# A change to a kernel

A Trainium2 kernel in raw Bass. Each change is traced through the code before it is run; then its result is given, and at the end why.

## The inputs

From the reference program:

~~~python
D_MODEL = 1024
BATCH = 1
SEQ = 512
DEPTH = 1
GRID_W = 64
CTX_LEN = 256
DN_HEADS = 4
DN_DK = 128
DN_DV = 128
DN_QK = DN_HEADS * DN_DK
DN_WIDTH = DN_HEADS * DN_DV
DN_CONV_DIM = 2 * DN_QK + DN_WIDTH
SHORT_CONV = 7
CHUNK = 64
CF_CH = 512
CF_K = 31
D_MIX = DN_WIDTH + CF_CH
OFF_Z = DN_CONV_DIM
OFF_BA = OFF_Z + DN_WIDTH
OFF_CF = OFF_BA + 4 * DN_HEADS
D_IN = OFF_CF + 2 * CF_CH
N_EXPERTS = 64
TOP_K = 6
N_GROUPS = 8
TOPK_GROUPS = 4
D_EXPERT = 256
D_SHARED = 256
ROUTED_SCALE = 2.5
MOE_BLOCK = 128
EPS = 1e-6
DEPTH_2 = 2
N_MIXERS = 2
N_RWKV = (DEPTH_2 + N_MIXERS - 1) // N_MIXERS
N_MLA = DEPTH_2 // N_MIXERS
NORM_EPS = 1e-6
RWKV_HEAD = 64
RWKV_HEADS = D_MODEL // RWKV_HEAD
DECAY_LORA = 64
ICLR_LORA = 64
GN_EPS = 64e-5
N_DIR = 2
MLA_HEADS = 16
QK_NOPE = 64
QK_ROPE = 32
V_HEAD = 64
Q_LORA = 384
KV_LORA = 256
MLA_GATE = MLA_HEADS * V_HEAD
MLA_IN = Q_LORA + KV_LORA + QK_ROPE + MLA_GATE
ROPE_THETA = 10000.0
Q_BLOCK = 128
_drawn_inputs = setup_inputs
def setup_inputs(seed=0):
    out = dict(first_inputs(seed))
    for name, value in second_inputs(seed + 1).items():
        if name != "x":
            out[name + "_2"] = value
    return out
def setup_inputs(seed=0):
    import zlib
    import numpy as np
    out = dict(_drawn_inputs(seed))
    spreads = {}
    factors = {'ctx': 3.147,
     'c_ctx': 4.871,
     'g_mix': 3.051,
     'dn_norm_g': 3.258,
     'cf_ln_g': 3.809,
     'cf_ln_b': 4.56,
     'g_final': 2.72,
     'norm_g_2': 3.564,
     'rwkv_w1_2': 8.0,
     'rwkv_w2_2': 8.0,
     'rwkv_a0_2': 8.0,
     'rwkv_k_k_2': 3.235,
     'rwkv_k_a_2': 3.672,
     'rwkv_lnx_g_2': 7.849,
     'rwkv_lnx_b_2': 8.0,
     'mla_q_norm_g_2': 8.0,
     'mla_w_qb_2': 3.534,
     'mla_kv_norm_g_2': 8.0}
    for name, (base, spread) in spreads.items():
        noise = np.random.default_rng([zlib.crc32(name.encode()), seed]).standard_normal(out[name].shape)
        drawn = base * np.exp(spread * noise) if base else spread * noise
        out[name] = jnp.asarray(drawn.astype(out[name].dtype))
    for name, factor in factors.items():
        out[name] = (out[name] * factor).astype(out[name].dtype)
    return out
~~~

## The kernel

This version passes the check below. Parts that the changes do not touch are left out, as marked.

~~~python
from contextlib import ExitStack, contextmanager
import concourse.bass as bass
from concourse import mybir
F32 = mybir.dt.float32
ALU = mybir.AluOpType
ACT = mybir.ActivationFunctionType
AX = mybir.AxisListType
P = 128
D = 1024
KD = D // P
TC, TX = 256, 512
NT = (TC + TX) // P
JC = TC // P
JX = TX // P
TT = TC + TX
# ... lines 16 to 25 left out
NE = 64
# ... lines 27 to 38 left out
def phase(nc, names, before=None, later=None):
# ... lines 40 to 63 left out
    def wait(self, back=0):
# ... lines 65 to 76 left out
RC = 32
# ... lines 78 to 85 left out
def constants():
# ... lines 87 to 126 left out
    for d in range(2):
        for level in range(LEVELS):
            b = 1 << level
            m = (s_ // b == t_ // b + 1) & (s_ // (2 * b) == t_ // (2 * b))
            if d:
                m = m.T
# ... lines 133 to 138 left out
    cos, sin = np.cos(ang.astype(np.float32)).T, np.sin(ang.astype(np.float32)).T
# ... lines 140 to 162 left out
    def __init__(self, K, S, buf, items, banks, ring=None):
        self.K, self.S, self.items, self.N = K, S, items, len(items)
# ... lines 165 to 333 left out
def norm_turn(K, tiles, gain, shift, known, ahead=None, room=()):
# ... lines 335 to 503 left out
def between(K, I, vecs, C, Ktok, Vtok, ba, G):
# ... lines 505 to 508 left out
    with ExitStack() as c, phase(nc, names) as (block, S):
        buf = lambda name, shape: c.enter_context(sbuf(nc, name, shape, F32))
        M = Stream(K, S, buf, [(vecs[0], I["w_mod"][0], I["b_mod"][0], n) for n in (10, 11)], (4, 5))
        sel = buf("row_selector", [2, 2, P])
# ... lines 513 to 518 left out
        both = by_tile(H1).unsqueeze(1).broadcast_to([P, 2, NT, H1])
# ... lines 520 to 528 left out
        def _(pool):
            broadcast_rows(pool, sel, (S["sel_a"], S["sel_set"]))
            M.add_bias(pool)
        @block.tensor
        def _(pe):
# ... lines 534 to 561 left out
            for h in range(2):
                pe.matmul(K.bank[h][:, :], sel[:, 0, :], M.row[0:2, h * 512:(h + 1) * 512], start=True, stop=True)\
# ... lines 564 to 643 left out
def broadcast_rows(pool, sel, sems):
    pool.memset(sel[:, :, :], 1.0).then_inc(sems[0], 1)
    pool.wait_ge(sems[0], 1)
    pool.affine_select(out=sel[:, :, :], in_=sel[:, :, :], compare_op=ALU.is_equal, fill=0.0, base=0,
                       pattern=[[-1, 2], [0, P]], channel_multiplier=1).then_inc(sems[1], 1)
def conformer(K, I, vecs, cfa, cfs, cfT):
# ... lines 650 to 652 left out
    with ExitStack() as c, phase(nc, names) as (block, S):
        buf = lambda name, shape: c.enter_context(sbuf(nc, name, shape, F32))
        M = Stream(K, S, buf, [(vecs[0], I["w_mod"][0], I["b_mod"][0], n) for n in range(4, 10)], (4, 5))
        sel = buf("row_selector", [2, 2, P])
# ... lines 657 to 700 left out
        def _(pool):
            broadcast_rows(pool, sel, (S["sel_a"], S["sel_set"]))
            M.add_bias(pool)
        @block.tensor
        def _(pe):
# ... lines 706 to 717 left out
            for h in range(2):
                pe.wait_ge(S["m_row"], h + 1)
                pe.matmul(K.bank[2 + h][:, :], sel[:, 0, :], M.row[0:2, h * 512:(h + 1) * 512], start=True, stop=True)\
# ... lines 721 to 925 left out
def delta_states(K, Ktok, Vtok, G, O, St, LT, IT, QE, lane_out):
# ... lines 927 to 931 left out
    with ExitStack() as c, phase(nc, names) as (block, S):
# ... lines 933 to 1081 left out
        def _(dve):
# ... lines 1083 to 1087 left out
            def crossed(i, d, level):
# ... lines 1089 to 1093 left out
                dve.tensor_tensor(Y[:, d], four(K.bank[(B_ if level == low else A_)[d]]), K.cross[d][level], ALU.mult)\
# ... lines 1095 to 1145 left out
def output_projection(K, srcT, w, gates, tiles, first_col, L, wb, delta=None, final=None):
# ... lines 1147 to 1291 left out
def router(K, I, wt, kept, R, rw, bias, mods, Wb, shared):
    nc, M = K.nc, mods.M
    with ExitStack() as c, phase(nc, "mm_done sig_done v_step", R, mods.H) as (block, S):
        buf = lambda name, shape: c.enter_context(sbuf(nc, "rt_" + name, shape, F32))
        kp = kept
        sc, sel, eq, run = (buf(n, [P, JX, NE]) for n in ("scores", "sel", "eq", "run"))
# ... lines 1298 to 1343 left out
        def _(dve):
# ... lines 1345 to 1348 left out
            step(dve.tensor_tensor(sel[:, :, :], sc[:, :, :], bias[:, :].unsqueeze(1).broadcast_to([P, JX, NE]), ALU.add))
            n = NE // GROUPS
            for j in range(JX):
                for g in range(GROUPS):
                    step.put(dve.max(top2[:, j * GROUPS + g, :], sel[:, j, g * n:(g + 1) * n]))
# ... lines 1354 to 1358 left out
            for g in range(GROUPS):
                part = sel[:, :, g * n:(g + 1) * n]
                step.put(dve.tensor_tensor(part, part, geq[:, :, g:g + 1].broadcast_to([P, JX, n]), ALU.add))
            step.wait()
            pick(dve, step, sel[:, :, :], kp[:, :, :], 6, NE, (top, eq[:, :, :], cnt, run[:, :, :], zero))
# ... lines 1364 to 1693 left out
def all_experts(K, B, idx, to_row, h_rows, ys, order, src, G):
# ... lines 1695 to 1698 left out
    with phase(nc, names, G) as (block, S):
# ... lines 1700 to 1703 left out
        T = N + 1
# ... lines 1705 to 1717 left out
        def _(pool):
# ... lines 1719 to 1731 left out
            for t in range(N):
                if t + RING_H < T:
                    gather(t + RING_H)
                scatter(t)
            for s in range(RING_H):
                pool.wait_ge(got[s], 16 * len(range(s, T, RING_H)))
# ... lines 1738 to 2056 left out
                mods.request(I, sp)
            norm_turn(K, range(JC, NT), K.mods[:, 1, 0, :, :], K.mods[:, 1, 1, :, :], K.inv,
                      ahead=ahead, room=[Wb[:, 0, :, :].rearrange("p w n -> p (w n)")[:, n * D:(n + 1) * D] for n in range(JX)])
            router(K, I, wt, kept, R, rw, bias, mods, Wb, shared)
        dispatch(K, wt, kept, w_of, extra, order, h_rows, idx, to_row, Wb, src, acc, mods, K.next_mods,
                 scratch["gate_rows"], steps, Hg, G)
        with ExitStack() as c2:
            yb = sb("slot_out", [P, RING_Y, D], F32, c2)
            XT = spare[:, JX * D:].rearrange("p (s k t) -> p s k t", s=RING_X, k=KD)
            act_, sg = sb("slot_act", [P, 2, DE], F32, c2), sb("slot_silu", [P, 2, DE], F32, c2)
            aT = sb("slot_act_t", [P, 2, 2, P], F32, c2)
            cols = sb("slot_cols", [P, AT_ONCE], U32, c2)
            B = (Wb, Hg, XT, act_, aT, sg, yb)
            owner = lambda u: src(nc.values_load(extra[0:1, bass.ds(u + 1, 1)], engines=(mybir.EngineType.SP,),
                                                 min_val=0, max_val=NE - 1))
            in_use = nc.values_load(extra[0:1, 0:1], min_val=0, max_val=FURTHER)
            all_experts(K, B, idx, to_row, h_rows, ys, order, src, G)
            with nc.Fori(0, FURTHER // 4) as v:
                with nc.If(in_use > v * 4):
                    further_experts(K, B, cols, idx, to_row, h_rows, ys, v * 2 + PASSES,
                                    [owner(v * 4 + n) for n in range(4)])
        combine(K, I, acc, ys, w_of, Wb[:, :, :, :].rearrange("p s w n -> p (s w n)"), K.inv)
V_, GATE_, N_RW = 0, 1, 2
DECAY = float(2.718281828459045 ** -0.5)
HEADS_SEMS = "w1_in wr0 wr1 w20 w21"
def low_rank_in(E):
    return E[:, :, :, :, :].rearrange("p d n c t -> p (d n c t)")[:, 0:2 * KD * 2 * LORA]\
        .rearrange("p (a k r) -> p a k r", a=2, k=KD)
def load_rk(I, sp, H, wr, w2, ct):
    s = ct % 2
    w_of = lambda n: I["rwkv_w_in_2"][0, n].rearrange("(k p) n -> p k n", p=P)
    for n in range(2):
        sp.dma_start(wr[:, s, :].rearrange("p (a k n) -> p a k n", a=2, k=KD)[:, n, :, :],
                     w_of(n)[:, :, ct * P:(ct + 1) * P]).then_inc(H[f"wr{s}"], 16)
    for n, w in enumerate((I["rwkv_w2_2"], I["rwkv_a2_2"])):
        sp.dma_start(w2[:, s, n, :], w[0].rearrange("d r n -> (d r) n")[:, ct * P:(ct + 1) * P]).then_inc(H[f"w2{s}"], 16)
def load_heads(I, sp, H, E, wr, w2):
    for a, w in enumerate((I["rwkv_w1_2"], I["rwkv_a1_2"])):
        for d in range(2):
            sp.dma_start(low_rank_in(E)[:, a, :, d * LORA:(d + 1) * LORA], w[0, d].rearrange("(k p) r -> p k r", p=P))\
                .then_inc(H["w1_in"], 16)
    load_rk(I, sp, H, wr, w2, 0)
def rwkv_heads(K, I, rw, fm, lane_in, lane_out, Dg, bonus, tokens, H, E, wr, w2):
    nc = K.nc
    CH, CT, NC = P // RC, KD, TT // RC
    SEGS = ((0, 512), (512, TT))
    names = ("x_out edges xx_sum xx_done lerped lerp_k par_in par_mm par_out rst_set ones_set sel_set lora_mm lora_out "
             "k_mm k_out kk_out sq_out hs_mm ss_out rt_out rn_out w_mm s_out scan g_out e_out a_mm a_out v t_out "
             "r_mm r_out f_ab f_all fm_st d_out x_mm x_out2 b_mm b_out l_st "
             "wv0 wv1 wv2 wg0 wg1 p_mm p_out st0 st1 st2 st3 lane_ld0 lane_ld1 lm_in entered lane_step diag_set lane_done lane_st0 lane_st1")
    with ExitStack() as c, phase(nc, names, H) as (block, S):
        buf = lambda name, shape: c.enter_context(sbuf(nc, "rh_" + name, shape, F32))
        xx, lerp = buf("xx", [P, KD, TT]), buf("lerp", [P, 2, KD, TT])
        tw, ta = buf("tw", [P, TT]), buf("ta", [P, TT])
        SQ = T = buf("sq", [P, TT])
        spare = K.const[:, CROSS_COL:CROSS_COL + 2 * TT]
        Kb, KK = spare[:, 0:TT], spare[:, TT:2 * TT]
        SG, A = buf("sig", [P, 2, TT]), buf("a", [P, 2, TT])
        sums, C = buf("sums", [P, TT]), buf("upto", [P, NC, RC + 1])
        rows, par, sel = buf("rows", [7 * KD, P]), buf("cols", [P, 7, KD]), buf("sel", [P, KD, 2])
        flat = lambda t: t[:, :, :].rearrange("p a n -> p (a n)")
        R = flat(K.gate)[:, 0:TT]
        rst = flat(K.gate)[:, 2 * TT:2 * TT + TT // 2]
        LC = flat(K.gate)[:, TT:2 * TT].rearrange("p (q n t) -> p q n t", q=2, t=RC)
        F = flat(K.X).rearrange("p (d a t) -> p d a t", d=2, a=4)
        w1 = low_rank_in(E)
        stage = flat(xx)[:, 0:2048].rearrange("p (s n) -> p s n", s=4)
        lanes_at = lambda n: flat(K.hT)[:, n * RC * RC:(n + 1) * RC * RC].rearrange("p (s t) -> p s t", t=RC)
        lin, wk, lm = (lanes_at(0), lanes_at(1)), (lanes_at(2), lanes_at(3)), lanes_at(4)
        pr = [flat(K.hT)[:, 5 * RC * RC + n * RC * RC // 4:5 * RC * RC + (n + 1) * RC * RC // 4] for n in range(2)]
        done = flat(xx)[:, 2048:2048 + 2 * RC * RC].rearrange("p (n s t) -> p n s t", n=2, t=RC)
        units = [(i, d, SCAN_TILES[d][i]) for i in range(NT) for d in range(2)]
        chunks = lambda t: t.rearrange("p (c t) -> p c t", t=RC)
        own = (slice(1, RC + 1), slice(0, RC))
        before = (slice(0, RC), slice(1, RC + 1))
        st, lane_st = (S["st0"], S["st1"], S["st2"], S["st3"]), (S["lane_st0"], S["lane_st1"])
        wr_in, w2_in, lane_ld = (S["wr0"], S["wr1"]), (S["w20"], S["w21"]), (S["lane_ld0"], S["lane_ld1"])
        W0, A0, KK_P, KA_P, RK_P = 0, 2, 4, 5, 6
        rk_w = lambda s: wr[:, s, :].rearrange("p (a k n) -> p a k n", a=2, k=KD)
        slot_w = lambda s: wr[:, s, :].rearrange("p (k n) -> p k n", k=KD)
# ... lines 2137 to 2142 stand in the diff
        late += [(1, GATE_, c0, 512, w, j) for c0, w in ((0, both_w), (512, f_w)) for j in range(NT)]
        @block.sync
        def _(sp):
            def store_features(ct):
                sp.wait_ge(S["f_all"], ct + 1)
                for n, (i, d, j) in enumerate(units):
                    sp.dma_start(fm[n][:, :, ct * P:(ct + 1) * P].rearrange("a p t -> p a t"),
                                 F[:, d, :, j * P:(j + 1) * P]).then_inc(S["fm_st"], 16)
            def store_cross(ct):
                sp.wait_ge(S["x_out2"], 2 * (ct + 1))
                for q in range(2):
                    sp.dma_start(lane_in.rearrange("n (h c) (s t) -> h (c s) n t", c=CH, t=RC)[2 * ct + q],
                                 LC[:, q, :, :]).then_inc(S["l_st"], 16)
            def load_lanes(i):
                if i >= 2:
                    sp.wait_ge(S["entered"], 2 * (i - 1))
                sp.dma_start(lin[i % 2], lane_in[2 * i:2 * i + 2].rearrange("u l (s t) -> (u l) s t", t=RC))\
                    .then_inc(lane_ld[i % 2], 16)
            def store_lanes(i):
                sp.wait_ge(S["lane_done"], 2 * (i + 1))
                sp.dma_start(lane_out[2 * i:2 * i + 2].rearrange("u l (s t) -> (u l) s t", t=RC), done[:, i % 2])\
                    .then_inc(lane_st[i % 2], 16)
            sp.dma_start(tokens.rearrange("(j p) n -> p j n", p=P), K.X[:, :, :]).then_inc(S["x_out"], 16)
            vecs = [I["rwkv_w0_2"][0, 0], I["rwkv_w0_2"][0, 1], I["rwkv_a0_2"][0, 0], I["rwkv_a0_2"][0, 1],
                    I["rwkv_k_k_2"][0], I["rwkv_k_a_2"][0], I["rwkv_r_k_2"][0].rearrange("h n -> (h n)")]
            for n, v in enumerate(vecs):
                sp.dma_start(rows[n * KD:(n + 1) * KD, :], v.rearrange("(k p) -> k p", p=P)).then_inc(S["par_in"], 16)
            load_rk(I, sp, H, wr, w2, 1)
            for ct in range(CT):
                if ct:
                    store_features(ct - 1)
                    store_cross(ct - 1)
                sp.wait_ge(S["k_mm"], 2 * (ct + 1))
                sp.wait_ge(S["a_mm"], ct + 1)
                sp.wait_ge(S["r_mm"], 2 * (ct + 1))
                if ct + 2 < CT:
                    load_rk(I, sp, H, wr, w2, ct + 2)
                else:
                    s = ct % 2
                    sp.dma_start(slot_w(s), w_of(2)[:, :, s * 256:(s + 1) * 256]).then_inc(S[f"wv{s}"], 16)
            store_features(CT - 1)
            sp.wait_ge(S["fm_st"], 16 * 2 * NT * CT)
            sp.wait_ge(S["x_mm"], CT)
            sp.dma_start(f_w, w_of(2)[:, :, 512:D]).then_inc(S["wv2"], 16)
            store_cross(CT - 1)
            sp.wait_ge(S["l_st"], 16 * 2 * CT)
            sp.wait_ge(S["lerped"], 6)
            sp.dma_start(lm, I["consts"][:, LANE_COL:LANE_COL + RC * RC].rearrange("p (s t) -> p s t", t=RC))\
                .then_inc(S["lm_in"], 16)
            load_lanes(0)
            load_lanes(1)
            sp.wait_ge(S["p_mm"], 2 * NT)
            sp.dma_start(both_w, w_of(3)[:, :, 0:512]).then_inc(S["wg0"], 16)
            load_lanes(2)
            load_lanes(3)
            store_lanes(0)
            store_lanes(1)
            sp.wait_ge(S["p_mm"], 3 * NT)
            sp.dma_start(f_w, w_of(3)[:, :, 512:D]).then_inc(S["wg1"], 16)
            load_lanes(4)
            load_lanes(5)
            for i in range(2, NT):
                store_lanes(i)
            for n in range(2):
                sp.wait_ge(lane_st[n], 16 * NT // 2)
        @block.tensor
        def _(pe):
            def heads_of_two(ct, part):
                s = ct % 2
                if part == "k":
                    pe.wait_ge(wr_in[s], 32 * (ct // 2 + 1))
# ... lines 2214 to 2219 stand in the diff
                        for k in range(KD):
                            mm = pe.matmul(K.bank[b][:, 0:t1 - t0], rk_w(s)[:, 1, k, :], lerp[:, 0, k, t0:t1],
                                           start=(k == 0), stop=(k == KD - 1))
                        mm.then_inc(S["k_mm"], 1)
                elif part == "hs":
                    pe.wait_ge(S["sq_out"], ct + 1)
                    if ct:
                        pe.wait_ge(S["ss_out"], 2 * ct)
                        pe.wait_ge(S["r_out"], 2 * ct)
                    for b, (t0, t1) in ((7, SEGS[0]), (3, SEGS[1])):
                        at = 256 * (b == 3)
                        mm = pe.matmul(K.bank[b][:, at:at + t1 - t0], K.const[:, MIX_COL + 4:SLOT_COL], SQ[:, t0:t1],
                                       start=True, stop=True)
                    mm.then_inc(S["hs_mm"], 1)
                elif part in ("w", "a"):
                    n = int(part == "a")
                    if n:
                        pe.wait_ge(S["s_out"], 4 * (ct + 1))
# ... lines 2238 to 2246 stand in the diff
                            ks = slice(d * LORA, (d + 1) * LORA)
                            out = low_rank_at(d, seg)
                            mm = pe.matmul(out, w2[ks, s, n, :], low[ks, t0:t1], start=True, stop=True)
                    mm.then_inc(S["w_mm"] if n == 0 else S["a_mm"], 1)
                else:
# ... lines 2252 to 2257 stand in the diff
                    for k in range(KD):
                        mm = pe.matmul(K.bank[2 + seg][:, 0:t1 - t0], rk_w(s)[:, 0, k, :], lerp[:, 1, k, t0:t1],
                                       start=(k == 0), stop=(k == KD - 1))
                    mm.then_inc(S["r_mm"], 1)
# ... lines 2262 to 2278 stand in the diff
            for a in range(2):
                if a:
                    pe.wait_ge(S["lerped"], 1 + a)
                for k in range(KD):
                    if a == 0:
                        pe.wait_ge(S["lerp_k"], k + 1)
                    for b, (t0, t1) in enumerate(SEGS):
                        mm = pe.matmul(K.bank[4 + 2 * a + b][:, 0:t1 - t0], w1[:, a, k, :], lerp[:, a, k, t0:t1],
                                       start=(k == 0), stop=(k == KD - 1))
                        if k == KD - 1:
                            mm.then_inc(S["lora_mm"], 1)
                if a == 0:
                    pe.wait_ge(S["par_in"], 16 * 7)
                    pe.transpose(K.bank[0][:, 0:7 * KD], rows[:, :], K.ident[0:7 * KD, 0:7 * KD]).then_inc(S["par_mm"], 1)
            pe.wait_ge(S["par_out"], 1)
            pe.wait_ge(S["sel_set"], 2)
            pe.wait_ge(S["lora_out"], 4)
            for ct in range(CT):
                if ct == 0:
# ... lines 2298 to 2316 stand in the diff
                if u == 2:
                    pe.wait_ge(S["r_out"], 2 * CT)
                if u >= 4:
                    pe.wait_ge(S["p_out"], u - 3)
                for k in range(KD):
                    mm = pe.matmul(K.bank[u % 4][:, 0:cols], lerp[:, n, k, j * P:(j + 1) * P], w[:, k, :],
                                   start=(k == 0), stop=(k == KD - 1))
# ... lines 2324 to 2329 stand in the diff
                act.wait_ge(S["x_mm"], ct + 1)
# ... lines 2331 to 2341 stand in the diff
                    for seg, (t0, t1) in enumerate(SEGS):
                        src = low_rank_at(d, seg)
                        act.activation(dst[:, d, t0:t1], src, ACT.Sigmoid, bias=par[:, base + d, ct:ct + 1])\
                            .then_inc(out, 1)
            for a in range(2):
                for b, (t0, t1) in enumerate(SEGS):
                    act.wait_ge(S["lora_mm"], 2 * a + b + 1)
                    act.activation((tw, ta)[a][:, t0:t1], K.bank[4 + 2 * a + b][:, 0:t1 - t0],
                                   (ACT.Tanh, ACT.Copy)[a]).then_inc(S["lora_out"], 1)
            act.wait_ge(S["par_out"], 1)
            for ct in range(CT):
                if ct:
                    act.wait_ge(S["f_ab"], 4 * ct)
                for seg, (t0, t1) in enumerate(SEGS):
                    act.wait_ge(S["k_mm"], 2 * ct + seg + 1)
                    src = K.bank[seg][:, 0:t1 - t0]
# ... lines 2358 to 2364 stand in the diff
                    act.wait_ge(S["f_all"], ct)
                    act.wait_ge(S["t_out"], ct)
                sigmoids(ct, SG, W0, S["w_mm"], S["s_out"])
                act.wait_ge(S["ss_out"], 2 * (ct + 1))
                act.activation(SQ[:, :], SQ[:, :], ACT.Sqrt).then_inc(S["rt_out"], 1)
                for d in range(2):
                    act.wait_ge(S["g_out"], 2 * ct + d + 1)
                    if ct:
                        act.wait_ge(S["d_out"], 2 * ct)
                    for n, sign in enumerate((1.0, -1.0)):
                        dst, src = (E[:, 1, n, :, 1:RC + 1], chunks(sums[:, :])) if d else (E[:, 0, n, :, :], C[:, :, :])
                        act.activation(dst, src, ACT.Exp, scale=sign * DECAY).then_inc(S["e_out"], 1)
# ... lines 2377 to 2382 stand in the diff
            def store(u):
                n, a, c0, cols, w, j = late[u]
                act.wait_ge(S["p_out"], u + 1)
                act.dma_start(rw[a, j * P:(j + 1) * P, c0:c0 + cols], stage[:, u % 4, 0:cols]).then_inc(st[u % 4], 16)
            for u, (n, a, c0, cols, w, j) in enumerate(late):
                act.wait_ge(S["p_mm"], u + 1)
                if u >= 4:
                    act.wait_ge(st[u % 4], 16 * (u // 4))
                act.activation(stage[:, u % 4, 0:cols], K.bank[u % 4][:, 0:cols], ACT.Silu if n else ACT.Copy)\
                    .then_inc(S["p_out"], 1)
                if u:
# ... lines 2394 to 2399 stand in the diff
        @block.gpsimd
        def _(pool):
            pool.memset(sel[:, :, :], 0.0).then_inc(S["rst_set"], 1)
            pool.memset(rst[:, :], 1.0).then_inc(S["rst_set"], 1)
            pool.wait_ge(S["rst_set"], 2)
            pool.memset(chunks(rst)[:, :, 0:1], 0.0).then_inc(S["rst_set"], 1)
            pool.wait_ge(S["lora_mm"], 4)
            for n in range(2):
                pool.memset(E[:, 1, n, :, 0:1], 1.0).then_inc(S["ones_set"], 1)
            for ct in range(CT):
                for d in range(2):
                    pool.wait_ge(S["e_out"], 4 * ct + 2 * d + 2)
                    at = RC * d
                    pool.tensor_copy(Dg[:, d, ct, :].unsqueeze(2), E[:, d, 1, :, at:at + 1]).then_inc(S["d_out"], 1)
            pool.wait_ge(S["d_out"], 2 * CT)
        @block.vector
        def _(dve):
            step = Chain(dve, S["v"])
            lane = Chain(dve, S["lane_step"])
            h = K.hT
            def mix(n, mu, slot):
                for k in range(KD):
                    ins = dve.scalar_tensor_tensor(out=lerp[:, slot, k, :], in0=xx[:, k, :],
                                                   scalar=K.colC[:, mu * KD + k:mu * KD + k + 1], in1=h[:, k, :],
                                                   op0=ALU.mult, op1=ALU.add)
                ins.then_inc(S["lerped"], 1)
            for t0, t1 in ((0, TC), (TC, TT)):
                dve.tensor_copy(xx[:, :, t0:t0 + 1], h[:, :, t0 + 1:t0 + 2])
                dve.tensor_copy(xx[:, :, t1 - 1:t1], h[:, :, t1 - 2:t1 - 1]).then_inc(S["edges"], 1)
            dve.wait_ge(S["edges"], 2)
            for k in range(KD):
                for t0, t1 in ((0, TC), (TC, TT)):
                    dve.tensor_tensor(xx[:, k, t0 + 1:t1 - 1], h[:, k, t0:t1 - 2], h[:, k, t0 + 2:t1], ALU.add)\
                        .then_inc(S["xx_sum"], 1)
                dve.wait_ge(S["xx_sum"], 2 * k + 2)
                dve.scalar_tensor_tensor(out=xx[:, k, :], in0=xx[:, k, :], scalar=0.5, in1=h[:, k, :],
                                         op0=ALU.mult, op1=ALU.subtract).then_inc(S["xx_done"], 1)
                dve.wait_ge(S["xx_done"], k + 1)
                dve.scalar_tensor_tensor(out=lerp[:, 0, k, :], in0=xx[:, k, :], scalar=K.colC[:, 4 * KD + k:4 * KD + k + 1],
                                         in1=h[:, k, :], op0=ALU.mult, op1=ALU.add).then_inc(S["lerp_k"], 1)
            dve.sem_inc(S["lerped"], 1)
            mix(1, 5, 1)
            dve.wait_ge(S["par_mm"], 1)
            dve.tensor_copy(par[:, :, :], K.bank[0][:, 0:7 * KD].rearrange("p (n k) -> p n k", k=KD)).then_inc(S["par_out"], 1)
            dve.wait_ge(S["par_out"], 1)
            dve.wait_ge(S["rst_set"], 3)
            for q in range(2):
                r = slice(q * HD, (q + 1) * HD)
                dve.tensor_copy(sel[r, :, q:q + 1], par[r, RK_P, :].unsqueeze(2)).then_inc(S["sel_set"], 1)
            dve.wait_ge(S["lora_mm"], 2)
            mix(2, 1, 0)
            dve.wait_ge(S["lora_mm"], 4)
            mix(3, 0, 1)
            def features(ct):
                last = ct == CT - 1
                if last:
                    dve.wait_ge(S["k_mm"], 2 * CT)
                    mix(4, 2, 0)
                dve.wait_ge(S["hs_mm"], ct + 1)
                for b, (t0, t1) in ((7, SEGS[0]), (3, SEGS[1])):
                    at = 256 * (b == 3)
                    dve.tensor_scalar(SQ[:, t0:t1], K.bank[b][:, at:at + t1 - t0], 1e-24, 1.0, ALU.max, ALU.mult)\
                        .then_inc(S["ss_out"], 1)
                for d in range(2):
                    dve.wait_ge(S["s_out"], 4 * ct + 2 * d + 2)
                    if ct:
                        dve.wait_ge(S["e_out"], 4 * ct)
                    if d:
                        dve.wait_ge(S["g_out"], 2 * ct + 1)
                    for n in range(2):
                        part = slice(n * TT // 2, (n + 1) * TT // 2)
                        scan = dve.tensor_tensor_scan(sums[:, part], rst, SG[:, d, part], 0.0, ALU.mult, ALU.add)
                        if d and n:
                            scan.then_inc(S["g_out"], 1)
                        else:
                            step.put(scan)
                    if d == 0:
                        step.wait()
                        step(dve.tensor_copy(C[:, :, 0:1], chunks(sums[:, :])[:, :, RC - 1:RC]))
                        dve.tensor_tensor(C[:, :, 1:RC + 1], C[:, :, 0:1].broadcast_to([P, NC, RC]),
# ... lines 2480 to 2485 left out
                dve.wait_ge(S["k_out"], 2 * (ct + 1))
# ... lines 2487 to 2512 left out
                dve.wait_ge(S["r_out"], 2 * (ct + 1))
                step(dve.tensor_tensor(T[:, :], SG[:, 0, :], SG[:, 1, :], ALU.add))
                dve.tensor_tensor(T[:, :], T[:, :], R[:, :], ALU.mult).then_inc(S["t_out"], 1)
                for d in range(2):
                    step.put(dve.tensor_tensor(chunks(F[:, d, FK_, :]), chunks(SG[:, d, :]), E[:, d, 1, :, own[d]], ALU.mult))
                if last:
                    dve.wait_ge(S["r_mm"], 2 * CT)
# ... lines 2520 to 2527 left out
            for ct in range(CT):
# ... lines 2529 to 2565 left out
def rwkv_scan(K, I, rw, Y, fm, lane_out, Dg):
    nc = K.nc
    CH, CT = P // RC, KD
# ... lines 2569 to 2571 left out
    with ExitStack() as c, phase(nc, names) as (block, S):
        buf = lambda name, shape: c.enter_context(sbuf(nc, "rs_" + name, shape, F32))
        RI, KI = buf("r_ident", [P, CT, CH, W]), buf("k_ident", [P, CT, CH, W])
        AT, BT, KT, RT = (buf(n, [P, CT, CH, RC]) for n in "abkr")
        TB = buf("inverse", [P, H2, P])
        LS = [K.X[:, :, :].rearrange("p j n -> p (j n)").rearrange("p (e k c n) -> p e k c n", e=2, k=CT, c=CH),
              buf("left", [P, 2, CT, CH, W])[:, :, :, :, :]]
# ... lines 2579 to 2594 left out
        def _(sp):
            def load(u, half):
# ... lines 2597 to 2612 left out
                for ch in range(CH):
                    rs = slice(ch * RC, (ch + 1) * RC)
                    sp.dma_start(TB[rs, hs, rs], lane_out[u].rearrange("(h c) (s t) -> c s h t", c=CH, t=RC)[ch][:, hs])\
                        .then_inc(t_in[half], 16)
            def values(u):
# ... lines 2618 to 2622 left out
                for ch in range(CH):
                    v = rw[V_, j * P + ch * RC:j * P + (ch + 1) * RC, :].rearrange("t (h n) -> t h n", n=HD)
                    for p in range(2):
                        sp.dma_start(RV[vside[p], u % 2, ch, p::2, :], v[:, p::2, :]).then_inc(v_in[u % 2], 16)
# ... lines 2627 to 2679 left out
        def _(pe):
# ... lines 2681 to 2684 left out
            def prepare(u, k):
# ... lines 2686 to 2692 left out
                for ch in range(CH):
                    for sides, lhs in ((sside, (BT[E_, k, ch, :], BT[O_, k, ch, :])),
                                       (vside, (KI[E_, k, ch, HD:W], KI[O_, k, ch, 0:RC]))):
                        for p, part in enumerate((E_, O_)):
                            m = pe.matmul(K.bank[scb(u, k)[p]][sides[p], ch * P:ch * P + W], lhs[p], RI[part, k, ch, :],
# ... lines 2698 to 2700 left out
                for ch in range(CH):
                    for p, part in enumerate((E_, O_)):
                        m = pe.matmul(K.bank[AB[p]][ch * RC:(ch + 1) * RC, 0:W], AT[part, k, ch, :], KI[part, k, ch, :],
# ... lines 2704 to 2713 left out
            def solve(u, q):
                n, ch = CH * u + q, chunk(u, q)
# ... lines 2716 to 2721 left out
                for k in range(CT):
                    for p in range(2):
                        h = 2 * k + p
                        m = pe.matmul(K.bank[SAB][sside[p], k * HD:(k + 1) * HD], W1[:, u % 2, h, ch * RC:(ch + 1) * RC],
                                      RV[:, u % 2, ch, h, :], start=True, stop=True)
                m.then_inc(S["sa_mm"], 1)
            def state(u, q):
                n, ch = CH * u + q, chunk(u, q)
# ... lines 2730 to 2736 left out
                for k in range(CT):
                    for p, part in enumerate((E_, O_)):
                        h = 2 * k + p
                        m = pe.matmul(K.bank[SB][part, k * HD:(k + 1) * HD], LS[u % 2][:, p, k, ch, RC:W],
                                      RV[:, u % 2, ch, h, :], start=True, stop=True)
                m.then_inc(S["s_mm"], 1)
            def output(u, q):
                n, ch = CH * u + q, chunk(u, q)
                if q % 2 == 0:
                    pe.wait_ge(S["y_out"], n // 2)
                for k in range(CT // 2):
                    for p in range(2):
                        for hg in range(2):
                            h = 8 * hg + 2 * k + p
                            at = (2 * (q % 2) + hg) * RC
                            m = pe.matmul(K.bank[YB][at:at + RC, (2 * k + p) * HD:(2 * k + p + 1) * HD],
                                          LS[u % 2][:, p, 4 * hg + k, ch, 0:RC], RV[:, u % 2, ch, h, :], start=True, stop=True)
                m.then_inc(S["y_mm"], 1)
            def slot(u):
# ... lines 2756 to 2771 left out
                if u + 1 < N:
                    carry(u + 1, CT - 1)
# ... lines 2774 to 2776 left out
        def _(dve):
# ... lines 2778 to 2798 left out
                    dve.tensor_tensor(dst, K.bank[AB[p]][:, 0:W], m, ALU.mult).then_inc(S["a_out"], 1)
            def state(u, q):
# ... lines 2801 to 2806 left out
                ch = chunk(nu, nq)
                at = units[nu][2] * CH + ch
                for p, part in enumerate((E_, O_)):
                    dve.tensor_tensor(RV[part, u % 2, ch, p::2, :],
                                      K.bank[SB][part, :].rearrange("p (k n) -> p k n", n=HD),
                                      Dg[part, d, :, at:at + 1].broadcast_to([HD, CT, HD]), ALU.mult)\
                        .then_inc(S["s_out"], 1)
            wide = lambda part: eye[part, :].unsqueeze(1).broadcast_to([part.stop - part.start, CT * CH, HD])
# ... lines 2815 to 2831 left out
        def _(act):
            def solved(u, q):
                n, ch = CH * u + q, chunk(u, q)
# ... lines 2835 to 2839 left out
                for p in range(2):
                    act.activation(RV[sside[p], u % 2, ch, p::2, :],
# ... lines 2842 to 2856 left out
            def left(s):
                for p, part in enumerate((E_, O_)):
                    act.activation(LS[s][part, p].rearrange("p k c n -> p (k c) n")[:, :, RC:W],
                                   eye[part, :].unsqueeze(1).broadcast_to([HD, CT * CH, HD]), ACT.Copy)\
# ... lines 2861 to 2865 left out
            for u in range(-1, N):
# ... lines 2867 to 2877 left out
                if u + 1 < N:
                    carried(u + 1, CT - 1)
def rwkv_readout(K, I, rw, Y, bonus, tokens, gate_rows):
# ... lines 2881 to 2883 left out
    with ExitStack() as c, phase(nc, names) as (block, S):
# ... lines 2885 to 2887 left out
        y, y2, bon, gate = (buf(n, [P, 2, D]) for n in ("y", "y2", "bonus", "gate"))
# ... lines 2889 to 2894 left out
        vec, silu, sel = buf("mod_vec", [P, 4, KD]), buf("mod_silu", [P, KD, 64]), buf("row_selector", [2, 2, P])
# ... lines 2896 to 2927 left out
        def _(pool):
            pool.memset(silu[:, :, :], 0.0).then_inc(S["vec_zero"], 1)
            broadcast_rows(pool, sel, (S["sel_a"], S["sel_set"]))
            pool.wait_ge(S["params_in"], 32)
            for j in range(NT):
                pool.wait_ge(in_bg[j % 2], 32 * (j // 2 + 1))
                v = bon[:, j % 2, :]
                pool.tensor_tensor(v.rearrange("p (k h n) -> p k h n", k=KD, n=HD), v.rearrange("p (k h n) -> p k h n", k=KD, n=HD),
                                   bonus[:, :, j, :].unsqueeze(3).broadcast_to([P, KD, 2, HD]), ALU.mult).then_inc(S["scaled"], 1)
# ... lines 2937 to 2944 left out
        def _(pe):
# ... lines 2946 to 2980 left out
            for h in range(2):
                pe.matmul(K.bank[2 + h][:, :], sel[:, 0, :], M.row[0:2, 2 * D + h * 512:2 * D + (h + 1) * 512],
# ... lines 2983 to 3084 left out
def rwkv_layer(K, I, scratch, dbg):
    nc = K.nc
    rw, Y = scratch["rwkv"], scratch["y"]
    with ExitStack() as c:
        sb = lambda name, shape, s=c: s.enter_context(sbuf(nc, name, shape, F32))
        Dg, bonus = sb("rwkv_decay", [P, 2, KD, TT // RC]), sb("rwkv_bonus", [P, KD, NT, 2])
        fm, lane_in, lane_out = scratch["features"], scratch["lane_in"], scratch["lane_out"]
        with ExitStack() as c2:
# ... lines 3093 to 3099 left out
            rwkv_heads(K, I, rw, fm, lane_in, lane_out, Dg, bonus, scratch["tokens"], H, E, wr, w2)
        rwkv_scan(K, I, rw, Y, fm, lane_out, Dg)
        rwkv_readout(K, I, rw, Y, bonus, scratch["tokens"], scratch["gate_rows"])
# ... lines 3103 to 3501 left out
def build(nc, I, out, scratch, dbg=None, stop=None):
    USED.clear()
    K = Kernel()
    K.nc = nc
    with ExitStack() as c:
        def sb(name, shape, stack=c):
            return stack.enter_context(sbuf(nc, name, shape, F32))
        K.const = sb("const", [P, CONST_COLS])
        K.colA, K.colB = sb("param_cols_a", [P, N_A]), sb("param_cols_b", [P, N_B])
        K.colC = sb("param_cols_c", [P, N_C])
        K.eps, K.one, K.gneps = sb("eps", [P, 1]), sb("one", [P, 1]), sb("gneps", [P, 1])
        K.X = sb("tokens", [P, NT, D])
        K.mods = sb("mod_cols", [P, 2, 2, KD, 2])
        K.gate = sb("mod_gate", [P, 2, D])
        K.next_mods = sb("next_mods", [P, 2, KD, 2])
        K.inv = sb("token_inv", [P, NT])
        K.psum = c.enter_context(nc.psum_tensor("psum", [P, 8 * 512], F32))
        K.bank = [K.psum[:, i * 512:(i + 1) * 512] for i in range(8)]
        part = lambda n: K.const[:, n * P:(n + 1) * P]
        K.ident, K.ones = part(0), part(1)
        K.inc, K.cum = (part(3), part(5)), (part(6), part(7))
        by4 = lambda ap: ap.unsqueeze(1).broadcast_to([P, 4, P])
        K.ident4 = by4(K.ident)
        K.incl4, K.strict4 = (by4(part(3)), by4(part(5))), (by4(part(2)), by4(part(4)))
        K.mask2 = [K.const[:, n * P:(n + 2) * P].rearrange("p (b t) -> p b t", b=2) for n in (2, 4)]
        K.before = part(2)
        K.zeros = sb("zeros", [P, NE])
        K.cos = [K.const[at:at + 32, ROPE_COL:ROPE_COL + TX] for at in (64, 0)]
        K.sin = [K.const[at:at + 32, ROPE_COL + TX:ROPE_COL + 2 * TX] for at in (64, 0)]
        K.same_head = K.const[:, MIX_COL + 4:SLOT_COL].unsqueeze(1).broadcast_to([P, 2, P])
        K.cross = [[by4(K.const[:, CROSS_COL + (d * LEVELS + n) * P:CROSS_COL + (d * LEVELS + n + 1) * P])
# ... lines 3533 to 3547 left out
    if dbg is None or name not in dbg:
# ... lines 3549 to 3606 left out
        K.hT = c.enter_context(sbuf(nc, "hT", [P, KD, TT], F32))
# ... lines 3608 to 3635 left out
~~~

## The check

Each version is built for the chip and then run in the instruction-level simulator with its race detector on. The run must end, and the outputs must be finite and agree with the reference within bounds. A version can fail by a data race, a semaphore race, a deadlock, NaN or inf, wrong values, a read of memory that it has not written, or a refusal by the build. The simulator fills memory that was never written with NaN and refuses most reads of bytes that still belong to an earlier tile.

## Change 1, to the kernel above

~~~diff
--- before.py
+++ after.py
@@ -2137,6 +2137,8 @@
         both_w = flat(wr).rearrange("p (k n) -> p k n", k=KD)
         f_w = flat(K.X)[:, 0:KD * 512].rearrange("p (k n) -> p k n", k=KD)
         low_rank_at = lambda d, seg: K.bank[4 + d][:, 0:512] if seg == 0 else (K.bank[6][:, 0:256], K.bank[1][:, 256:512])[d]
+        cross_bank = lambda ct: (0, 7) if ct + 1 < CT else (4, 5)
+        bonus_bank = lambda ct: 2 if ct + 1 < CT else 6
         w_of = lambda n: I["rwkv_w_in_2"][0, n].rearrange("(k p) n -> p k n", p=P)
         late = [(0, V_, c0, n, w, j) for c0, n, w in ((0, 256, slot_w(0)), (256, 256, slot_w(1)), (512, 512, f_w))
                 for j in range(NT)]
@@ -2214,6 +2216,8 @@
                     if ct:
                         pe.wait_ge(S["k_out"], 2 * ct)
                         pe.wait_ge(S["kk_out"], 2 * ct)
+                    if ct > 1:
+                        pe.wait_ge(S["x_out2"], 2 * (ct - 1))
                     for b, (t0, t1) in enumerate(SEGS):
                         if ct and b:
                             pe.wait_ge(S["a_out"], 4 * ct)
@@ -2238,9 +2242,6 @@
                     else:
                         pe.wait_ge(w2_in[s], 32 * (ct // 2 + 1))
                         pe.wait_ge(S["k_out"], 2 * ct + 2)
-                        if ct:
-                            pe.wait_ge(S["x_out2"], 2 * ct)
-                            pe.wait_ge(S["b_out"], ct)
                     low = (tw, ta)[n]
                     for seg, (t0, t1) in enumerate(SEGS):
                         for d in range(2):
@@ -2252,6 +2253,7 @@
                     seg = int(part == "r1")
                     if ct:
                         pe.wait_ge(S["r_out"], 2 * ct)
+                        pe.wait_ge(S["b_out"], ct)
                     if seg:
                         pe.wait_ge(S["ss_out"], 2 * (ct + 1))
                     t0, t1 = SEGS[seg]
@@ -2262,17 +2264,24 @@
             def cross(ct):
                 pe.wait_ge(S["a_out"], 4 * (ct + 1))
                 pe.wait_ge(S["f_ab"], 4 * (ct + 1))
+                if ct + 1 < CT:
+                    pe.wait_ge(S["k_out"], 2 * (ct + 2))
+                    pe.wait_ge(S["kk_out"], 2 * (ct + 2))
+                    pe.wait_ge(S["ss_out"], 2 * (ct + 2))
                 for n, (i, d, j) in enumerate(units):
                     for ch in range(CH):
                         at = j * P + ch * RC
                         for q in range(2):
                             r = slice(q * HD, (q + 1) * HD)
-                            mm = pe.matmul(K.bank[4 + q][ch * RC:(ch + 1) * RC, n * RC:(n + 1) * RC],
+                            mm = pe.matmul(K.bank[cross_bank(ct)[q]][ch * RC:(ch + 1) * RC, n * RC:(n + 1) * RC],
                                            F[r, d, FB_, at:at + RC], F[r, d, FA_, at:at + RC], start=True, stop=True)
                 mm.then_inc(S["x_mm"], 1)
+            def bonuses(ct):
                 pe.wait_ge(S["t_out"], ct + 1)
+                if ct + 1 < CT:
+                    pe.wait_ge(S["r_out"], 2 * (ct + 1))
                 for j in range(NT):
-                    mm = pe.matmul(K.bank[6][:, 2 * j:2 * j + 2], T[:, j * P:(j + 1) * P], sel[:, ct, :],
+                    mm = pe.matmul(K.bank[bonus_bank(ct)][:, 2 * j:2 * j + 2], T[:, j * P:(j + 1) * P], sel[:, ct, :],
                                    start=True, stop=True)
                 mm.then_inc(S["b_mm"], 1)
             pe.wait_ge(S["w1_in"], 64)
@@ -2298,19 +2307,22 @@
                     pe.wait_ge(S["lerped"], 3)
                 heads_of_two(ct, "k")
                 if ct:
-                    cross(ct - 1)
+                    bonuses(ct - 1)
                 heads_of_two(ct, "w")
                 heads_of_two(ct, "hs")
                 if ct == 0:
                     pe.wait_ge(S["lerped"], 4)
                 heads_of_two(ct, "r0")
                 heads_of_two(ct, "a")
+                if ct:
+                    cross(ct - 1)
                 heads_of_two(ct, "r1")
             for u, (n, _, c0, cols, w, j) in enumerate(late):
                 if j == 0:
                     pe.wait_ge(S["lerped"], 5 + n)
                     pe.wait_ge(S[("wv0", "wv1", "wv2", "wg0", "wg1")[u // NT]], 16)
                 if u == 0:
+                    pe.wait_ge(S["x_out2"], 2 * (CT - 1))
                     pe.wait_ge(S["k_out"], 2 * CT)
                     pe.wait_ge(S["kk_out"], 2 * CT)
                     pe.wait_ge(S["a_out"], 4 * CT)
@@ -2324,6 +2336,7 @@
                 mm.then_inc(S["p_mm"], 1)
                 if u == 3:
                     cross(CT - 1)
+                    bonuses(CT - 1)
         @block.scalar
         def _(act):
             def cross_out(ct):
@@ -2331,11 +2344,12 @@
                 if ct:
                     act.wait_ge(S["l_st"], 16 * 2 * ct)
                 for q in range(2):
-                    act.activation(LC[:, q, :, :], K.bank[4 + q][:, 0:2 * NT * RC].rearrange("p (n t) -> p n t", t=RC),
-                                   ACT.Copy).then_inc(S["x_out2"], 1)
+                    act.activation(LC[:, q, :, :], K.bank[cross_bank(ct)[q]][:, 0:2 * NT * RC]
+                                   .rearrange("p (n t) -> p n t", t=RC), ACT.Copy).then_inc(S["x_out2"], 1)
+            def bonus_out(ct):
                 act.wait_ge(S["b_mm"], ct + 1)
-                act.activation(bonus[:, ct, :, :], K.bank[6][:, 0:2 * NT].rearrange("p (j h) -> p j h", h=2), ACT.Copy)\
-                    .then_inc(S["b_out"], 1)
+                act.activation(bonus[:, ct, :, :], K.bank[bonus_bank(ct)][:, 0:2 * NT].rearrange("p (j h) -> p j h", h=2),
+                               ACT.Copy).then_inc(S["b_out"], 1)
             def sigmoids(ct, dst, base, mm, out):
                 act.wait_ge(mm, ct + 1)
                 for d in range(2):
@@ -2358,7 +2372,7 @@
                     act.activation(KK[:, t0:t1], src, ACT.Copy, scale=par[:, KK_P, ct:ct + 1]).then_inc(S["kk_out"], 1)
                     act.activation(Kb[:, t0:t1], src, ACT.Copy).then_inc(S["k_out"], 1)
                 if ct:
-                    cross_out(ct - 1)
+                    bonus_out(ct - 1)
                 act.wait_ge(S["kk_out"], 2 * (ct + 1))
                 act.activation(SQ[:, :], KK[:, :], ACT.Square).then_inc(S["sq_out"], 1)
                 if ct:
@@ -2377,6 +2391,8 @@
                 act.wait_ge(S["r_mm"], 2 * ct + 1)
                 act.activation(R[:, 0:512], K.bank[2][:, :], ACT.Copy).then_inc(S["r_out"], 1)
                 sigmoids(ct, A, A0, S["a_mm"], S["a_out"])
+                if ct:
+                    cross_out(ct - 1)
                 act.wait_ge(S["r_mm"], 2 * ct + 2)
                 act.activation(R[:, 512:TT], K.bank[3][:, 0:TT - 512], ACT.Copy).then_inc(S["r_out"], 1)
             act.wait_ge(S["lerped"], 6)
@@ -2394,6 +2410,7 @@
                     store(u - 1)
                 if u == 4:
                     cross_out(CT - 1)
+                    bonus_out(CT - 1)
             store(len(late) - 1)
             for q in range(4):
                 act.wait_ge(st[q], 16 * len(range(q, len(late), 4)))
~~~

### Trace

**Step 1. Hunks in order.**
- 2137: adds `cross_bank` ((0, 7), last trip (4, 5)) and `bonus_bank` (2, last trip 6).
- 2214: part "k" waits `x_out2 >= 2*(ct-1)` when `ct > 1`.
- 2238: part "w" loses its waits on `x_out2` and `b_out`.
- 2252: parts "r0"/"r1" gain `b_out >= ct`.
- 2262: `cross` waits `k_out`, `kk_out`, `ss_out` for one trip further and changes banks. `bonuses` becomes its own function, with an `r_out` wait.
- 2298: PE order becomes k, bonuses(ct-1), w, hs, r0, a, cross(ct-1), r1. The late loop at `u == 0` waits `x_out2 >= 2*(CT-1)`.
- 2324: `bonuses(CT-1)` follows `cross(CT-1)`.
- 2331: `bonus_out` is split off `cross_out`.
- 2358: `bonus_out(ct-1)` takes the old place of `cross_out`.
- 2377: `cross_out(ct-1)` moves behind `sigmoids(ct, A, ...)`.
- 2394: the tail calls both evacuations.

**Step 2. Bank map.** Columns are fp32; one bank holds 512.
- k: bank 0 [0:512], bank 1 [0:256].
- w and a: banks 4, 5, 6 [0:256], 1 [256:512].
- hs: bank 7, bank 3 [256:512].
- r: bank 2, bank 3 [0:256].
- cross: `2*NT*RC` = 384 columns, banks 0 and 7.
- bonus: 12 columns, bank 2.

All fit. CT = 8.

**Step 3. Can cross(ct-1) strike bank 0 or 7 while it is being read?** Inside PE trip ct, with argument ct-1, the waits become `k_out >= 2*(ct+1)`, `kk_out >= 2*(ct+1)` and `ss_out >= 2*(ct+1)`. Trip 1 requires 4 of each. ScalarE's reads of bank 0 for trip 1 are the Copies that raise `kk_out` and `k_out`; VectorE's read of bank 7 raises `ss_out`. All are complete at 4, so no read remains when cross writes. Trip 7 requires 16, which are the final counts.

**Step 4. Can the next writer of 0 or 7 destroy cross results?** k(2) waits `x_out2 >= 2`, which both Copies of `cross_out(0)` supply. k(7) waits for 12, through `cross_out(5)`. hs(ct) writes bank 7 later on the same PE queue, behind that wait. k(1) has no predecessor. The late product with `u == 0` writes bank 0 and waits for 14, through `cross_out(6)`. That closes both banks.

**Step 5. Bonus in bank 2.** bonuses(0) in trip 1 waits `t_out >= 1` and `r_out >= 2`, so the read `R[:, 0:512]` from bank 2 is over. r0(1) writes bank 2 only after `b_out >= 1`, raised by `bonus_out(0)`. In trip 7 the values are `t_out >= 7`, `r_out >= 14`, `b_out >= 7`. The last bonus lies in bank 6, so it does not touch late banks 0 to 3.

**Step 6. Did the removed waits in "w" guard anything else?** They guarded banks 4, 5 and 6 against cross and bonus reads. Those banks are now used by them only for ct = 7, after the last a. Their other reader is `sigmoids(ct-1, A, ...)`; k(ct) waits `a_out >= 4*ct` at b = 1, before w(ct). Bank 1's low half is covered by `k_out >= 2*ct+2`. cross(7) waits `a_out >= 32`, so banks 4, 5 and 6 are free at the tail, and bonuses(7) follows it on the same queue.

**Step 7. Row tiles.** The two q halves use SBUF partitions 0–63 and 64–127, hence different row tiles. The Trainium skill's PSUM page says that TensorE writes from different row tiles must not meet in one bank. q = 0 goes only to bank 0 or 4 and q = 1 only to bank 7 or 5. The matmuls just before, a(ct), use 4, 5, 6 and 1; r1 behind uses 3. No shared bank is in flight. Each output is one `start=True` matmul, so cleared written-bits break no open sum. The four ch values cover partitions 0–127 and the 12 units cover columns 0–383, so `cross_out` reads nothing unwritten.

**Step 8. T shares its buffer with SQ (`SQ = T = buf("sq", ...)`).** bonuses(ct-1) reads T, and Square(ct) overwrites it. ScalarE runs `bonus_out(ct-1)`, with `b_mm >= ct`, before the Square. The bonus matmuls are therefore complete first. This is why only the bonus half stayed early.

**Step 9. Does a cycle of waits arise?** Trip 1:
- PE: k(1), then bonuses(0) needs `t_out` 1 and `r_out` 2, from r0(0) and r1(0), already issued.
- ScalarE: copies k, `bonus_out(0)`, Square, w sigmoids after w(1), square root after hs(1), Exp, R, a sigmoids after a(1), then `cross_out(0)`, needing `x_mm >= 1`.
- PE: cross(0) sits before r1(1) and needs `ss_out >= 4`, which features(1) raises near its start, and `f_ab >= 4`, from features(0).
- ScalarE then takes the second half of R, after r1(1).

Middle trip 4: k(4) needs `x_out2 >= 6`. `cross_out(2)` raises it in ScalarE trip 3, before that trip's last R. `cross_out(2)` needs `l_st` 384 = 16·2·12/… is wrong as a count; step 10 corrects it.

**Step 10. Correction, and the sync queue.** The wait is `16 * 2 * ct`, so `cross_out(2)` needs 64, that is four stores from store_cross(0) and store_cross(1). Sync runs store_cross(1) in its trip 2, after `x_out2 >= 4`, which `cross_out(1)` gives in ScalarE trip 2. Sync in trip ct now blocks until after a(ct). What it still owes then is load_rk(ct+2), not needed until k(ct+2). store_features(ct-1) precedes that block, so features(ct) can still get its F stores. LC is rewritten only after its earlier stores have landed. No cycle shows.

**Step 11. Tail.** PE at `u == 3` runs cross(7) and bonuses(7); ScalarE reaches both evacuations at `u == 4`. PE needs `p_out >= 1` for `u == 4`, which ScalarE raises at u = 0. ScalarE at u = 4 needs `p_mm >= 5`, and PE provides it. `f_w` overwrites F only after `x_mm >= CT`. wv0 and wv1 are loaded without cross(7).

**Step 12. F under a later reader.** cross(ct-1) reads `F[r, d, FB_, ...]` and `FA_` after w, hs and a of trip ct, where before it ran ahead of w(ct). Can features(ct) overwrite FA_ or FB_ first? The old order forced cross(ct-1) before `w_mm`, hence before `s_out`; that implicit protection is gone. The writes and waits of those two parts stand in 2487 to 2512, left out, so whether VectorE waits on `x_mm` there cannot be read. The printed code names such dependencies even where order implies them: Sync waits on `k_mm`, `a_mm` and `r_mm` together. If such a wait stands there, it makes no cycle: of VectorE's work cross(ct-1) needs only features(ct-1) and the early `ss_out` of features(ct). This place stays open, with no printed fault.

**Step 13. Weighing.** Banks, T, LC and wait counts close on printed lines. The riskiest new PSUM access, cross(ct-1) into banks 0 and 7, is closed by `pe.wait_ge(S["ss_out"], 2 * (ct + 2))` with its neighbours, and by k's new `x_out2` wait. The residual risk is a data race on F, should the unseen features lines lack a wait on `x_mm`. The forecast is that the version passes.

Verdict before the run: it passes the check (chance of passing: 68 in 100).

### Result

The version passed the check. It also gave the right result on a Trainium2 chip.

## Why change 1 passed

A near version failed with a data race:

~~~text
PsumBankConflict: PSUM bank conflict (core 0): PE WRITE(psum) and the earlier Activation READ(psum) both use PSUM bank 0, partitions 0-31, and nothing orders them: the earlier instruction is Activation instruction #657 and engine PE is only synchronized with Activation instructions through #656.
Prior Instruction I-13429 : ACT Activation wait:S[l_st]>=192 out=[dt.float32@mod_gate_1_set+768:[[2048, 128], [1, 384]]] in=[dt.float32@psum_set:[[4096, 128], [1, 384]], 0, 1, 0] func=ActivationFunctionType.Copy  update:S[x_out2]++1
[cut]
~~~

From that version to this one:

~~~diff
--- before.py
+++ after.py
@@ -2323,4 +2323,5 @@
                     pe.wait_ge(S[("wv0", "wv1", "wv2", "wg0", "wg1")[u // NT]], 16)
                 if u == 0:
+                    pe.wait_ge(S["x_out2"], 2 * (CT - 1))
                     pe.wait_ge(S["k_out"], 2 * CT)
                     pe.wait_ge(S["kk_out"], 2 * CT)
~~~

The easiest place to break is the hand-over of bank 0 to the late products. `cross_bank` now puts the q = 0 half of the crossing result in bank 0 for every trip but the last, and ScalarE runs `cross_out(ct - 1)` after `sigmoids(ct, A, A0, ...)`. For the last such trip that is `cross_out(6)`, which waits `l_st` 16·2·6 = 192. The late loop writes `K.bank[u % 4]`, so u = 0 writes bank 0.

Its other waits on ScalarE, `k_out` and `kk_out` at 16 and `a_out` at 32, are all raised before that Copy. Only `pe.wait_ge(S["x_out2"], 2 * (CT - 1))` covers it: 14 is reached only when both Copies of `cross_out(6)` have finished.

The near version lacks exactly this line. Its message names the Copy with `wait:S[l_st]>=192` reading PSUM bank 0, 384 columns, as Activation #657, and says PE is synchronized only through #656, likely the last sigmoid that raises `a_out`. The PE writer is not named; likely it is the u = 0 product.

The PSUM page of the Trainium skill gives the rule: two engines may not touch one bank and quadrant at once. No cycle follows, since cross(6) is issued before u = 0 on PE and store_cross(5) brings `l_st` to 192.

The trace in hindsight. The forecast was right. Step 4 decided it: it found that the late product with u = 0 writes bank 0 and "waits for 14, through `cross_out(6)`", which is the line the near version lacks. Step 13 ranked the `ss_out` wait and k's `x_out2` wait first instead, though both are real guards.

Step 9 is false at "`l_st` 384 = 16·2·12/…": `cross_out(2)` waits 16·2·2 = 64, as step 10 says.

Step 12 rested on left-out lines: whether features(ct) waits for cross(ct-1) before rewriting `FA_` and `FB_`. The clean race detector settles that this run orders them; which line does so is not printed. The absence of a cycle, argued in steps 9 to 11, is settled for the simulator by the pass and for the chip by its own run.

To carry over. When a PSUM evacuation is moved later on its engine and its result to another bank, find every later writer of that bank, including the first trips of the next loop, and check that the writer's engine is by then synchronized with the evacuating engine through that evacuation or a later compute instruction, rather than only through an earlier one.
